# A change to a kernel

A Trainium2 kernel in raw Bass. Each change is traced through the code before it is run; then its result is given, and at the end why.

## The inputs

From the reference program:

~~~python
D_MODEL = 1024
BATCH = 1
SEQ = 256
DEPTH = 1
N_HEADS = 8
HEAD_DIM = 64
ATTN_WIDTH = N_HEADS * HEAD_DIM
MOBA_BLOCK = 256
MOBA_TOPK = 3
Q_CHUNK = 64
NUM_BUCKETS = 32
MAX_DISTANCE = 128
POOL_WINDOWS = (2, 4, 8, 16)
POOL_GROUPS = 4
POOL_GROUP_DIM = 128
POOL_WIDTH = POOL_GROUPS * POOL_GROUP_DIM
N_BRANCHES = 2
IN_COLS = 3 * ATTN_WIDTH + POOL_WIDTH + N_BRANCHES * D_MODEL
N_EXPERTS = 32
TOP_K = 4
D_EXPERT = D_MODEL
SWIGLU_LIMIT = 7.0
SWIGLU_ALPHA = 1.702
EXPERT_BLOCK = 128
PLE_DIM = 256
RMS_EPS = 1e-6
kernel_name = "hybrid_moba_pool_moe_block"
_drawn_inputs = setup_inputs
def setup_inputs(seed: int = 0) -> dict:
    key = jax.random.key(seed)
    ks = jax.random.split(key, 24)
    def nrm(k, shape, scale):
        return jax.random.normal(k, shape, jnp.float32) * scale
    D, E, F = D_MODEL, N_EXPERTS, D_EXPERT
    return {
        "x": nrm(ks[0], (BATCH, SEQ, D), 1.0),
        "p": nrm(ks[1], (DEPTH, BATCH, SEQ, PLE_DIM), 1.0),
        "rel_bias": nrm(ks[2], (NUM_BUCKETS, N_HEADS), 0.5),
        "norm_mix_g": 1.0 + nrm(ks[3], (DEPTH, D), 0.05),
        "w_in": nrm(ks[4], (DEPTH, D, IN_COLS), D ** -0.5),
        "pool_w": nrm(ks[5], (DEPTH, POOL_GROUPS, POOL_GROUP_DIM, POOL_GROUP_DIM), POOL_GROUP_DIM ** -0.5),
        "pool_scale": 1.0 + nrm(ks[6], (DEPTH, POOL_WIDTH), 0.1),
        "w_o_attn": nrm(ks[7], (DEPTH, ATTN_WIDTH, D), ATTN_WIDTH ** -0.5),
        "w_o_pool": nrm(ks[8], (DEPTH, POOL_WIDTH, D), POOL_WIDTH ** -0.5),
        "w_out": nrm(ks[9], (DEPTH, D, D), D ** -0.5),
        "norm_ffn_g": 1.0 + nrm(ks[10], (DEPTH, D), 0.05),
        "router_w": nrm(ks[11], (DEPTH, D, E), D ** -0.5),
        "router_b": nrm(ks[12], (DEPTH, E), 0.01),
        "w_gate_up": nrm(ks[13], (DEPTH, E, D, 2 * F), D ** -0.5),
        "b_gate_up": nrm(ks[14], (DEPTH, E, 2 * F), 0.02),
        "w_down": nrm(ks[15], (DEPTH, E, F, D), F ** -0.5),
        "b_down": nrm(ks[16], (DEPTH, E, D), 0.02),
        "norm_ple_g": 1.0 + nrm(ks[17], (DEPTH, D), 0.05),
        "w_ple_gate": nrm(ks[18], (DEPTH, D, D), D ** -0.5),
        "w_ple_proj": nrm(ks[19], (DEPTH, PLE_DIM, D), PLE_DIM ** -0.5),
        "norm_final_g": 1.0 + nrm(ks[20], (D,), 0.05),
    }
def setup_inputs(seed=0):
    import zlib
    import numpy as np
    out = dict(_drawn_inputs(seed))
    spreads = {}
    factors = {'router_b': 2.729, 'b_gate_up': 6.04, 'b_down': 6.945, 'norm_ple_g': 7.255}
    for name, (base, spread) in spreads.items():
        noise = np.random.default_rng([zlib.crc32(name.encode()), seed]).standard_normal(out[name].shape)
        drawn = base * np.exp(spread * noise) if base else spread * noise
        out[name] = __import__('jax').numpy.asarray(drawn.astype(out[name].dtype))
    for name, factor in factors.items():
        out[name] = (out[name] * factor).astype(out[name].dtype)
    return out
~~~

## The kernel

This version passes the check below. Parts that the changes do not touch are left out, as marked.

~~~python
import math
from contextlib import ExitStack
import numpy as np
import concourse.bass as bass
from concourse import mybir
P = 128
D = 1024
T = 256
TB = T // P
KD = D // P
HEADS = 8
DH = 64
AW = HEADS * DH
NW = 2 * D
BUCKETS = 32
MAX_DISTANCE = 128
WINDOWS = (2, 4, 8, 16)
GROUPS = len(WINDOWS)
E = 32
TOP_K = 4
SLOTS = 64
N_EXTRA = 16
LIMIT = 7.0
ALPHA = 1.702
PLE = 256
EPS = 1e-6
NEG = -3.0e38
BANK = 512
BLOCK = NW // KD
BLOCKS = (0, 1, 2, 3, 6, 7, 4, 5) + tuple(range(8, 16))
N_IN = len(BLOCKS)
UNSPLIT = 2
RAW, HI = 4, 3
PLACES = [(u % RAW, RAW + u % HI) for u in range(N_IN)] + [(7, 11), (8, 5), (9, 6), (10, 0)] \
    + [(1, 12), (2, 11), (3, 7), (4, 8)]
U_O, U_OUT = N_IN, N_IN + 4
C_MIX, C_FFN, C_PLE, C_POOL, C_RW, C_BGU = 0, 8, 16, 24, 28, 28 + KD * E
N_PACK = C_BGU + E * 16
ALU = mybir.AluOpType
ACT = mybir.ActivationFunctionType
AX = mybir.AxisListType.X
# ... lines 42 to 46 left out
    def __init__(self, eng, sem):
        self.eng, self.sem, self.n = eng, sem, 0
    def __call__(self, ins):
        ins.then_inc(self.sem, 1)
        self.n = self.n + 1
        self.eng.wait_ge(self.sem, self.n)
def wait_pos(eng, sem, value):
    if not isinstance(value, int) or value > 0:
        eng.wait_ge(sem, value)
def block_kernel(nc, x, x_t, p_t, pack, rel_bias, bucket_of, w_in, pool_w, w_o_attn, w_o_pool, w_out,
                 router_b, w_gate_up, w_down, b_down, w_ple_gate, w_ple_proj, norm_final_g, out):
    ctx = ExitStack()
    with ctx:
        def sb(name, shape, dt=F32):
            return ctx.enter_context(nc.sbuf_tensor(name, shape, dt))
        def sem(name):
            return ctx.enter_context(nc.semaphore(name))
        bias_rows = nc.dram_tensor("bias_rows", (HEADS, P, 384), F32).ap()
        def sb_split(name, *shape):
            at = (nc.sbuf_base + 31) // 32 * 32
            return sb(name, [P, *shape]), [
                nc.alloc_sbuf_tensor_at(f"{name}_split{i}", [P, NW], F32R, offset=at + 4 * NW * i)
                for i in range(math.prod(shape) // NW)]
        ring, ring_split = sb_split("ring", 20, NW)
# ... lines 71 to 130 left out
        wpp = ring[:, 4, :].rearrange("p (j n) -> p j n", j=2)
        pt_sb = ring[:, 5, 0:512].rearrange("p (j t) -> p j t", j=2)
# ... lines 133 to 136 left out
        def stat(a, n=1):
            return small[:, a:a + n]
        ps = ctx.enter_context(nc.psum_tensor("ps", [P, 8 * BANK], F32))
        def bank(b, n=1):
            return ps[:, b * BANK:(b + n) * BANK]
        s_xt = [sem(f"xt_landed{i}") for i in range(2)]
        s_norms, s_pack, s_pw, s_x, s_relb, s_rb, s_bd = (sem(n) for n in (
# ... lines 144 to 146 left out
        s_first = sem("first_half_unit_landed")
        s_win = [sem(f"w_in_landed{i}") for i in range(RAW)]
        s_wo = [sem(f"{n}_landed") for n in ("w_o_pool", "w_o_attn")]
        s_wout = [sem(f"wout_landed{i}") for i in range(2)]
        s_gu = [[sem(f"gu_landed{h}_{k}") for k in range(KD)] for h in range(2)]
        s_dn = [sem(f"down_landed{u}") for u in range(4)]
        s_dn_last = [sem(f"late_down_landed{u}") for u in range(4)]
        s_ple_proj, s_fg = sem("ple_proj_landed"), sem("final_g_landed")
        s_out = sem("out_stored")
        consts_made, eps_ready = sem("consts_made"), sem("eps_ready")
# ... lines 157 to 162 left out
        h_hi_ready, h_lo_ready = sem("h_hi_ready"), sem("h_lo_ready")
        unit_used, hi_ready, lo_ready = sem("w_in_unit_used"), sem("weight_hi_ready"), sem("weight_lo_ready")
        part_hi, last_lo_ready = sem("merged_hi_ready"), sem("last_weight_lo_ready")
        merged_full = sem("merged_full")
# ... lines 167 to 191 left out
        pickg_ready, selt_done, sel_ready = sem("pick_g_ready"), sem("sel_turned"), sem("sel_ready")
        gu_used, gu_out, gut_done, gut_read = (sem(n) for n in (
            "gu_used", "gu_evacuated", "gu_turned", "gu_turned_read"))
        glu_ready, sig_ready, hid_ready = sem("glu_ready"), sem("sigmoid_ready"), sem("hid_ready")
        dn_used, y_ready, scat_done, added = (sem(n) for n in ("down_used", "y_ready", "scatter_done", "added"))
        pproj_done, pproj_out = sem("ple_proj_done"), sem("ple_proj_evacuated")
        fin_sq, fin_sum, fin_sqrt, fin_rstd = (sem(n) for n in (
            "final_squares", "final_sum", "final_sqrt", "final_rstd"))
# ... lines 200 to 203 left out
        def two_chunks(w, u):
            return w[2 * u * P:(2 * u + 2) * P, :].rearrange("(j p) n -> p j n", p=P)
        def slot2(s):
            return ring[:, s, :].rearrange("p (j n) -> p j n", j=2)
        def landed(eng, u):
            if u < U_O:
                eng.wait_ge(s_win[u % RAW], 16 * (u // RAW + 1))
            elif u < U_OUT:
                eng.wait_ge(s_wo[(u - U_O) // 2], 32)
            else:
                eng.wait_ge(s_wout[(u - U_OUT) // 2], 32)
        def split_in(u):
            return u - UNSPLIT + 1
        def hi_of(u):
            return ring_split[PLACES[u][1]][:, :]
        def lo_of(u):
            return ring_split[PLACES[u][0]][:, :]
        @block.sync
        def _(sp):
            def load_gu(e, h, k, landed):
                src = w_gate_up[e] if isinstance(e, int) else w_gate_up[bass.ds(e, 1)].rearrange("o d f -> (o d) f")
                sp.dma_start(ring[:, 8 * h + k, :], src[k * P:(k + 1) * P, :]).then_inc(landed, 16)
            def load_down(e, u, landed):
                src = w_down[e] if isinstance(e, int) else w_down[bass.ds(e, 1)].rearrange("o d f -> (o d) f")
                sp.dma_start(slot2(16 + u), two_chunks(src, u)).then_inc(landed, 16)
            half = BLOCK * KD // 2
            for i in range(2):
                sp.dma_start(x_raw[:, 4 * i:4 * i + 4, :], x_t[4 * i * P:4 * (i + 1) * P, :]
                             .rearrange("(c p) t -> p c t", p=P)).then_inc(s_xt[i], 16)
                sp.dma_start(ring[:, 0, i * half:(i + 1) * half], w_in[BLOCKS[0], :, i * half:(i + 1) * half]
                             ).then_inc(s_win[0] if i else s_first, 16)
            def load_in(u):
                if u >= RAW:
                    sp.wait_ge(unit_used, u - RAW + 1)
                sp.dma_start(ring[:, PLACES[u][0], :], w_in[BLOCKS[u]]).then_inc(s_win[u % RAW], 16)
            for u in range(1, RAW):
                load_in(u)
            sp.dma_start(consts[:, C_RW:], pack[:, C_RW:]).then_inc(s_pack, 16)
            sp.dma_start(pw_sb, pool_w.rearrange("g c d -> c g d")).then_inc(s_pw, 16)
            sp.dma_start(rb_bc[:, :], router_b.partition_broadcast(P)).then_inc(s_rb, 16)
            sp.wait_ge(bias_copied, 1)
            sp.dma_start(bias_rows[:, :, :], bias_v.unsqueeze(1).to_broadcast([HEADS, P, 384])).then_inc(s_bias_out, 16)
            load_in(4)
            load_in(5)
            sp.wait_ge(s_bias_out, 16)
            for par in range(2):
                src = bass.AP(tensor=bias_rows.tensor, offset=par * P * 384 + P - 1,
                              ap=[[384 - 1, P], [2 * P * 384, 4], [1, T]])
                sp.dma_start(bias[:, 4 * par:4 * par + 4, :], src).then_inc(s_bias_in, 16)
            for u in range(6, N_IN):
                load_in(u)
                if u >= N_IN - 4:
                    i = u - (N_IN - 4)
                    sp.dma_start(slot2(PLACES[U_O + i][0]), two_chunks(*wo_units[i])).then_inc(s_wo[i // 2], 16)
            for i in range(4):
                sp.wait_ge(unit_used, min(N_IN - 2 + i, N_IN))
                sp.dma_start(ring[:, PLACES[U_OUT + i][0], :], w_out[i]).then_inc(s_wout[i // 2], 16)
            sp.dma_start(acc[:, :, :], x.rearrange("(b p) d -> p b d", p=P)).then_inc(s_x, 16)
# ... lines 262 to 288 left out
            for half in range(2):
                sp.dma_start(bd_half[half], b_down[:, half * BANK:(half + 1) * BANK]).then_inc(s_bd, 16)
            def next_gu(e, h, chunks=range(KD)):
                for k in chunks:
                    sp.wait_ge(gu_used, (e - 2) * KD + k + 1)
                    load_gu(e, h, k, s_gu[h][k])
            def next_down(e):
                for u in range(4):
                    sp.wait_ge(dn_used, (e - 1) * 4 + u + 1)
                    load_down(e, u, s_dn[u])
            GU_FIRST = 2
            def next_both(e, h):
                next_gu(e, h, range(GU_FIRST))
                next_down(e - 2)
                next_gu(e, h, range(GU_FIRST, KD))
            next_gu(2, 0)
            next_gu(3, 1)
            next_down(1)
            with sp.Fori(2, E // 2 - 1) as it:
                for h in range(2):
                    next_gu(2 * it + h, h)
                    next_down(2 * it + h - 2)
            for h in range(2):
                next_both(E - 2 + h, h)
            sp.wait_ge(gu_used, (E - 1) * KD)
            next_down(E - 2)
            for u in range(4):
                sp.dma_start(slot2(u), two_chunks(w_down[E - 1], u)).then_inc(s_dn_last[u], 16)
            sp.dma_start(pt_sb, p_t.rearrange("(j p) t -> p j t", p=P)).then_inc(s_ple_proj, 16)
            sp.dma_start(wpp, w_ple_proj.rearrange("(j p) n -> p j n", p=P)).then_inc(s_ple_proj, 16)
            for u in range(4):
                sp.wait_ge(dn_used, (E - 2) * 4 + u + 1)
                sp.dma_start(slot2(16 + u), two_chunks(w_ple_gate, u)).then_inc(s_dn[u], 16)
            sp.dma_start(fg_bc, norm_final_g.partition_broadcast(P)).then_inc(s_fg, 16)
            sp.wait_ge(lists_ready, 1)
            n_extra = sp.value_load(lists[0:1, 2 * N_EXTRA:2 * N_EXTRA + 1], min_val=0, max_val=N_EXTRA)
            with sp.If(n_extra > 0):
                with sp.Fori(0, n_extra) as i:
                    e = sp.value_load(lists[0:1, bass.ds(i, 1)], min_val=0, max_val=E - 1)
                    sp.wait_ge(gu_used, (i + E) * KD)
                    for k in range(KD):
                        load_gu(e, 1, k, s_gu[1][k])
                    sp.wait_ge(dn_used, (i + E) * 4)
                    for u in range(4):
                        src = w_down[bass.ds(e, 1)].rearrange("o d f -> (o d) f")
                        sp.dma_start(slot2(u), two_chunks(src, u)).then_inc(s_dn_last[u], 16)
            for b in range(TB):
                sp.wait_ge(fin_ready, 2 * b + 2)
                sp.dma_start(out[b * P:(b + 1) * P, :], gate_s[:, b, :]).then_inc(s_out, 16)
            sp.wait_ge(s_out, 32)
        @block.gpsimd
# ... lines 340 to 374 left out
        def _(act):
# ... lines 376 to 389 left out
            act.activation(h_hi, h_t, ACT.Copy).then_inc(h_hi_ready, 1)
            def hi(u):
                landed(act, u)
                if u < U_O:
                    wait_pos(act, unit_used, u - HI + 1)
                elif u < U_OUT:
                    wait_pos(act, unit_used, (0, 14, 15, 13)[u - U_O])
                elif u == U_OUT:
                    act.wait_ge(pv_done, 2)
                else:
                    act.wait_ge(po_done, 4)
                act.activation(hi_of(u), ring[:, PLACES[u][0], :], ACT.Copy).then_inc(hi_ready, 1)
            act.wait_ge(sumsq_done, 1)
            act.wait_ge(eps_ready, 1)
            act.activation(row256[:, :], bank(4)[:, 0:T], ACT.Sqrt, bias=stat(0), scale=1.0 / D).then_inc(rms_sqrt, 1)
            act.wait_ge(bias_mm, 1)
            act.wait_ge(consts_made, 2)
            act.activation(bias_v[:, 0:256], bank(5)[0:HEADS, 0:256], ACT.Copy).then_inc(bias_copied, 1)
            for u in range(UNSPLIT, 10):
                hi(u)
            act.wait_ge(unit_used, 8)
            act.wait_ge(col_ready, 1)
            for b in range(TB):
                act.activation(v_n[:, b, :], bank(4 + b), ACT.Copy, scale=stat(2 + b)).then_inc(v_out, 1)
            def g_sigmoid(i):
                act.wait_ge(g_scaled, i + 1)
                g2 = g_t[:, 2 * i:2 * i + 2, :].rearrange("p c t -> p (c t)")
                act.activation(g2, g2, ACT.Sigmoid).then_inc(g_out, 1)
            hi(10)
            for i in range(8):
                g_sigmoid(i)
                if i < 7:
                    hi(11 + i)
                if i == 4:
                    act.wait_ge(max_ready, 1)
                    for h in range(HEADS):
                        act.activation(prob1[:, h, :], prob1[:, h, :], ACT.Exp, bias=stat(40 + h),
                                       accum_out=stat(56 + h)).then_inc(exp_done, 1)
                    act.wait_ge(max_ready, 2)
                    for h in range(HEADS):
                        act.activation(prob0[:, h, :], prob0[:, h, :], ACT.Exp, bias=stat(48 + h),
                                       accum_out=stat(64 + h)).then_inc(exp_done, 1)
            for i in (8, 9):
                act.wait_ge(pooled_done, i - 7)
                for j in range(2):
                    g = 2 * (i - 8) + j
                    last = act.activation(pool2_hi[:, g, :], bank(6 + i % 2)[:, j * T:(j + 1) * T], ACT.Copy,
                                          scale=consts[:, C_POOL + g:C_POOL + g + 1])
                last.then_inc(g_out, 1)
            for i in range(0, 6, 2):
                act.wait_ge(probt_done, i + 1)
                act.activation(prob_t[:, 4 * i:4 * i + 4, :].rearrange("p j q -> p (j q)"), bank(i),
                               ACT.Copy).then_inc(probt_out, 1)
            hi(U_O + 2)
            act.wait_ge(probt_done, 6)
            for i in range(2):
                act.wait_ge(pv_done, i + 1)
                act.activation(attn_hi[:, 2 * i:2 * i + 2, :].rearrange("p c t -> p (c t)"), bank(6 + i),
                               ACT.Copy).then_inc(attn_hi_out, 1)
            for u in range(U_O + 3, U_OUT + 4):
                hi(u)
            for jj in range(4):
                act.wait_ge(merged_full, jj + 1)
                act.activation(merged_hi[:, 2 * jj:2 * jj + 2, :].rearrange("p c t -> p (c t)"),
                               mid[:, jj * BANK:(jj + 1) * BANK], ACT.Copy).then_inc(part_hi, 1)
            def squares(b, cols, at):
                act.activation(xg[:, :, :, :].rearrange("p a c s -> p (a c s)")[:, cols], acc[:, b, cols], ACT.Square,
                               accum_out=stat(at)).then_inc(sq_ready, 1)
            def root(b, of, bias):
                act.activation(stat(10 + b), stat(of), ACT.Sqrt, bias=stat(bias), scale=1.0 / D).then_inc(sqrt_ready, 1)
            def normed(b):
                act.wait_ge(rstd_ready, b + 1)
                act.activation(hfn[:, b, :], acc[:, b, :], ACT.Copy, scale=stat(12 + b)).then_inc(norm_ready, 1)
            def logits_evac(b):
                act.wait_ge(logits_mm, b + 1)
                act.activation(lt_sb[:, b, :], bank(b)[:, 0:P], ACT.Copy).then_inc(logits_out, 1)
            for n in range(2):
                for b in range(TB):
                    act.wait_ge(x1_ready, 2 * n + b + 1)
                    if n + b:
                        act.wait_ge(sq_ready, 2 * n + b)
                    squares(b, slice(n * BANK, (n + 1) * BANK), 8 + b if n else (1, 4)[b])
                    if n:
                        act.wait_ge(sq_ready, 3 + b)
# ... lines 474 to 484 left out
            def sigmoid_glu(n):
                act.wait_ge(glu_ready, n + 1)
                act.activation(sg, g_act, ACT.Sigmoid, scale=ALPHA).then_inc(sig_ready, 1)
            def evac_gu(n):
                act.wait_ge(gu_used, n * KD + KD)
                wait_pos(act, gut_done, n)
                act.activation(gu_sb[:, :], bank(0, 2), ACT.Copy).then_inc(gu_out, 1)
            def evac_sel(n):
                act.wait_ge(selt_done, n + 1)
                act.wait_ge(scat_done, 2 * n + 2)
                act.activation(sel[:, :], bank(4)[:, 0:T], ACT.Copy).then_inc(sel_ready, 1)
            def evac_y(n):
                act.wait_ge(dn_used, n * 4 + 4)
                wait_pos(act, scat_done, 2 * n + 2)
                act.activation(y_sb[:, :], bank(7), ACT.Copy).then_inc(y_ready, 1)
            def evac_gathered(n):
                act.wait_ge(gath_done, n + 1)
                wait_pos(act, xt_done, n)
                act.activation(spare[:, :], bank(6), ACT.Copy).then_inc(xn_ready, 1)
            def act_step(e):
                sigmoid_glu(e - 1)
                evac_gu(e)
                evac_gathered(e + 1)
                evac_sel(e - 1)
                evac_y(e - 1)
            act.wait_ge(gates_ready, 1)
            evac_gathered(0)
            act.wait_ge(gates_turned, 1)
            act.activation(gate_rows, bank(5)[0:E, 0:T], ACT.Copy).then_inc(gate_rows_ready, 1)
            evac_gu(0)
            act.wait_ge(lists_ready, 1)
            evac_gathered(1)
            act_step(1)
            with act.Fori(2, E - 1) as e:
                act_step(e)
            sigmoid_glu(E - 2)
            evac_gu(E - 1)
            evac_sel(E - 2)
            evac_y(E - 2)
            sigmoid_glu(E - 1)
            evac_y(E - 1)
            evac_sel(E - 1)
            def evac_ple_proj(i):
                act.wait_ge(pproj_done, i + 1)
                act.activation(pproj[:, i // 2, i % 2 * BANK:(i % 2 + 1) * BANK], bank(i), ACT.Copy).then_inc(pproj_out, 1)
            evac_ple_proj(0)
            act.wait_ge(lists_ready, 1)
            n_extra = act.value_load(lists[0:1, 2 * N_EXTRA:2 * N_EXTRA + 1], min_val=0, max_val=N_EXTRA)
            with act.If(n_extra > 0):
                with act.Fori(0, n_extra) as i:
                    n = i + E
                    evac_gathered(n)
                    evac_sel(n)
                    evac_gu(n)
                    sigmoid_glu(n)
                    evac_y(n)
            evac_ple_proj(1)
            evac_ple_proj(2)
            for b in range(TB):
                act.wait_ge(x2_ready, b + 1)
                act.wait_ge(sq_ready, 4 + b)
                squares(b, slice(0, D), 8 + b)
                if b == 0:
                    evac_ple_proj(3)
            for b in range(TB):
                act.wait_ge(sq_ready, 5 + b)
                root(b, 8 + b, 0)
            for b in range(TB):
                act.wait_ge(rstd_ready, 3 + b)
                for n in range(2):
                    act.wait_ge(gate_done, 2 * b + n + 1)
                    act.activation(gate_s[:, b, n * BANK:(n + 1) * BANK], bank(2 * b + n), ACT.Sigmoid,
                                   scale=stat(12 + b)).then_inc(gate_out, 1)
                act.activation(stat(60 + b), stat(0), ACT.Sqrt)
                for n in range(2):
                    act.wait_ge(x3_ready, 2 * b + n + 1)
                    act.activation(hfn[:, b, n * BANK:(n + 1) * BANK], acc[:, b, n * BANK:(n + 1) * BANK], ACT.Square,
                                   accum_out=stat(16 + 2 * b + n)).then_inc(fin_sq, 1)
                act.wait_ge(fin_sum, b + 1)
                act.activation(stat(72 + b), stat(74 + b), ACT.Sqrt, bias=stat(0), scale=1.0 / D).then_inc(fin_sqrt, 1)
                if b == 0:
                    act.activation(stat(62), stat(0), ACT.Sigmoid)
                act.wait_ge(fin_rstd, b + 1)
                act.activation(gate_s[:, b, BANK:D], gate_s[:, b, BANK:D], ACT.Copy,
                               scale=stat(76 + b)).then_inc(fin_ready, 1)
        @block.tensor
        def _(pe):
            def mm(o, l, r, start, stop, **kw):
                return pe.matmul(o, l, r, start=start, stop=stop, **kw)
            pe.wait_ge(consts_made, 2)
            def three(o, w_hi, w_lo, x_hi, x_lo, start, stop, act_first=False):
                for i, (w, x) in enumerate(((w_hi, x_hi), (w_hi, x_lo), (w_lo, x_hi))):
                    l, r = (x, w) if act_first else (w, x)
                    last = mm(o, l, r, start and i == 0, stop and i == 2)
                return last
            for k in range(KD):
                if k % 4 == 0:
                    pe.wait_ge(s_xt[k // 4], 16)
                    pe.wait_ge(s_win[0] if k else s_first, 16)
                pe.wait_ge(h_ready[k % 2], k // 2 + 1)
                for j in range(2):
                    last = mm(ps[:, j * T:(j + 1) * T], ring[:, 0, k * BLOCK + j * P:k * BLOCK + (j + 1) * P],
                              h_t[:, k, :], k == 0 and j == 0, k == KD - 1, skip_group_check=True)
            last.then_inc(unit_used, 1)
            pe.wait_ge(squares_added, 1)
            mm(bank(4)[:, 0:T], ones[:, :], x_ss, True, True).then_inc(sumsq_done, 1)
            pe.wait_ge(s_relb, 32)
            mm(bank(5)[0:HEADS, 0:T], relb[:, :], onehot, True, True).then_inc(bias_mm, 1)
            landed(pe, 1)
            for j in range(2):
                for k in range(KD):
                    last = mm(bank(1)[:, j * T:(j + 1) * T], ring[:, 1, k * BLOCK + j * P:k * BLOCK + (j + 1) * P],
                              h_t[:, k, :], k == 0, k == KD - 1)
            last.then_inc(unit_used, 1)
            pe.wait_ge(row_ready, 1)
            pe.wait_ge(bias_copied, 1)
# ... lines 601 to 603 left out
            def columns_unit(u, b):
                pe.wait_ge(lo_ready, split_in(u))
                for j in range(2):
                    for k in range(KD):
                        at = slice(k * BLOCK + j * P, k * BLOCK + (j + 1) * P)
                        last = three(bank(b)[:, j * T:(j + 1) * T], hi_of(u)[:, at], lo_of(u)[:, at],
                                     h_hi[:, k, :], h_lo[:, k, :], k == 0, k == KD - 1)
                return last.then_inc(unit_used, 1)
            pe.wait_ge(h_lo_ready, 1)
            for u, b in ((2, 2), (3, 3), (4, 6), (5, 7)):
                columns_unit(u, b)
            pe.wait_ge(col_ready, 1)
            for u in (6, 7):
                pe.wait_ge(lo_ready, split_in(u))
                for b in range(TB):
                    for k in range(KD):
                        at, t = slice(k * BLOCK, (k + 1) * BLOCK), slice(b * P, (b + 1) * P)
                        last = three(bank(4 + b)[:, (u - 6) * BLOCK:(u - 5) * BLOCK], hi_of(u)[:, at], lo_of(u)[:, at],
                                     h_hi[:, k, t], h_lo[:, k, t], k == 0, k == KD - 1, True)
                last.then_inc(unit_used, 1)
            def g_pair(i):
                if i >= 2:
                    pe.wait_ge(g_scaled, i - 1)
                columns_unit(8 + i, 6 + i % 2)
# ... lines 628 to 631 left out
            for c in range(4):
                for h in range(2):
                    hp, r = 4 * h + c, slice(h * DH, (h + 1) * DH)
                    last = mm(ps[:, hp * T:(hp + 1) * T], q_t[r, c, P:T], k_t[r, c, :], True, True)
            last.then_inc(scores_done, 1)
            pe.wait_ge(v_out, 2)
            for c in range(4):
                for h in range(2):
                    hp, r = 4 * h + c, slice(h * DH, (h + 1) * DH)
                    last = mm(ps[:, 4 * BANK + hp * P:4 * BANK + (hp + 1) * P], q_t[r, c, 0:P], k_t[r, c, 0:P],
                              True, True)
            last.then_inc(scores_done, 1)
# ... lines 644 to 673 left out
            for which, hi_in, lo_in, first, done in ((0, pool2_hi, pool2_lo, 0, po_done),
                                                     (1, attn_hi, attn_lo, 4, ao_done)):
                pe.wait_ge(attn_out if which else pool_lo_out, 2)
                pe.wait_ge(lo_ready, split_in(U_O + 2 * which + 1))
                for jj in range(4):
                    for j in range(2):
# ... lines 680 to 686 left out
            def turn_x(b, chunks):
                for c in chunks:
                    last = pe.transpose(bank(4 + 2 * b, 2)[:, c * P:(c + 1) * P], acc[:, b, c * P:(c + 1) * P],
                                        ident[:, :])
                last.then_inc(turned, 1)
# ... lines 692 to 704 left out
            def logits_t(b, chunks):
                for c in chunks:
                    q = c % 4
                    last = mm(bank(b)[E * q:E * (q + 1), 0:P], rw[:, c, :], hf_t[b][:, c, :], c < 4, c >= 4)
                if c == KD - 1:
                    last.then_inc(logits_mm, 1)
            def logits(b):
                pe.wait_ge(logits_out, b + 1)
                pe.transpose(bank(b)[:, P:2 * P], lt_sb[:, b, :], ident[:, :]).then_inc(logits_done, 1)
# ... lines 714 to 739 left out
            pe.wait_ge(chosen_ready, 2)
            mm(bank(2)[:, E:2 * E], tri[:, :], chosen[:, 1, :], False, True).then_inc(rank_done, 1)
            def gather(n, h, scattered):
                pe.wait_ge(pick_ready, n + 1)
                wait_pos(pe, added, 2 * scattered)
                wait_pos(pe, xg_ready, n)
                for b in range(TB):
                    for half in range(2):
                        last = mm(bank(6)[SLOTS * half:SLOTS * (half + 1), :], pick[:, h, b, :],
                                  hfn[:, b, half * BANK:(half + 1) * BANK], b == 0, b == TB - 1)
                last.then_inc(gath_done, 1)
            def turn_gathered(n):
                pe.wait_ge(xn_ready, n + 1)
                for c in range(4):
                    last = pe.transpose(bank(6)[:, c * P:(c + 1) * P], spare[:, c * P:(c + 1) * P], ident[:, :])
                last.then_inc(xt_done, 1)
            def turn_sel(n, scattered):
                pe.wait_ge(pickg_ready, n + 1)
                pe.wait_ge(added, 2 * scattered)
                for b in range(TB):
                    last = pe.transpose(bank(4)[:, b * P:(b + 1) * P],
                                        pick_g[:, b, :, :].rearrange("p a s -> p (a s)"), ident[:, :])
                last.then_inc(selt_done, 1)
            def gate_up(n, h, landed):
                pe.wait_ge(xg_ready, n + 1)
                wait_pos(pe, gu_out, n)
                for k in range(KD):
                    pe.wait_ge(s_gu[h][k], landed)
                    for q in range(4):
                        half = slice(SLOTS * (q % 2), SLOTS * (q % 2 + 1))
                        last = mm(bank(q // 2)[half, :], xg[:, h, k, :], ring[:, 8 * h + k, q * BANK:(q + 1) * BANK],
                                  k == 0, k == KD - 1)
                    last.then_inc(gu_used, 1)
            def down(n, scattered, landed, first=16, arrivals=s_dn):
                pe.wait_ge(hid_ready, n + 1)
                wait_pos(pe, added, 2 * scattered)
                hid4 = hid.rearrange("p (b q a s) -> p b q a s", b=2, q=2, a=2)
                for u in range(4):
                    pe.wait_ge(arrivals[u], landed)
                    for j in range(2):
                        k = 2 * u + j
                        for half in range(2):
                            last = mm(bank(7)[SLOTS * half:SLOTS * (half + 1), :], hid4[:, k // 4, k % 2, k // 2 % 2, :],
                                      slot2(first + u)[:, j, half * BANK:(half + 1) * BANK], k == 0, k == KD - 1)
                    last.then_inc(dn_used, 1)
            def turn_gu(n):
                pe.wait_ge(gu_out, n + 1)
                wait_pos(pe, gut_read, n)
                pairs = gu_sb[:, :].rearrange("p (t r k) -> p t r k", t=4, k=2)
                for kind in range(2):
                    for t in range(4):
                        last = pe.transpose(bank(2 + kind)[:, t * P:(t + 1) * P], pairs[:, t, :, kind], ident[:, :])
                last.then_inc(gut_done, 1)
            def scatter(n, scattered, gathered):
                pe.wait_ge(y_ready, n + 1)
                pe.wait_ge(sel_ready, n + 1)
                pe.wait_ge(added, 2 * scattered)
                for b in range(TB):
                    if b == 1:
                        pe.wait_ge(xg_ready, gathered)
                    for half in range(2):
                        r = slice(SLOTS * half, SLOTS * (half + 1))
                        last = mm(bank(4 + 2 * b + half), sel[r, b * P:(b + 1) * P], y_sb[r, :], True, True)
                    last.then_inc(scat_done, 1)
            pe.wait_ge(norm_ready, 2)
            gather(0, 0, 0)
            mm(bank(3)[0:1, 0:E], ones[:, 0:1], chosen[:, 0, :], True, False)
            mm(bank(3)[0:1, 0:E], ones[:, 0:1], chosen[:, 1, :], False, True).then_inc(count_done, 1)
            pe.wait_ge(gates_ready, 1)
            for b in range(TB):
# ... lines 810 to 820 left out
            for b in range(TB):
                for half in range(2):
                    last = mm(bank(4 + 2 * b + half), gate_rows[:, b * P:(b + 1) * P], bd_half[half], True, True)
                last.then_inc(scat_done, 1)
            def pe_step(e, h, gu_landed):
                gate_up(e, h, gu_landed)
                gather(e + 1, 1 - h, e)
                turn_sel(e - 1, e)
                down(e - 1, e, e * 16)
                turn_gathered(e + 1)
                turn_gu(e)
                scatter(e - 1, e, e + 2)
            pe_step(1, 1, 16)
            with pe.Fori(1, E // 2 - 1) as it:
                for h in range(2):
                    pe_step(2 * it + h, h, it * 16 + 16)
            pe_step(E - 2, 0, 8 * E)
            gate_up(E - 1, 1, 8 * E)
            turn_sel(E - 2, E - 1)
            down(E - 2, E - 1, 16 * (E - 1))
            turn_gu(E - 1)
            scatter(E - 2, E - 1, E)
            down(E - 1, E, 16, 0, s_dn_last)
            turn_sel(E - 1, E)
            def ple_proj(b, n):
                for k in range(2):
                    last = mm(bank(2 * b + n), pt_sb[:, k, b * P:(b + 1) * P], wpp[:, k, n * BANK:(n + 1) * BANK],
                              k == 0, k == 1)
                last.then_inc(pproj_done, 1)
            pe.wait_ge(s_ple_proj, 32)
            ple_proj(0, 0)
            scatter(E - 1, E, E)
            pe.wait_ge(lists_ready, 1)
            n_extra = pe.value_load(lists[0:1, 2 * N_EXTRA:2 * N_EXTRA + 1], min_val=0, max_val=N_EXTRA)
            with pe.If(n_extra > 0):
                with pe.Fori(0, n_extra) as i:
                    n = i + E
                    gather(n, 1, n + 1)
                    turn_sel(n, n + 1)
                    turn_gathered(n)
                    pe.wait_ge(pproj_out, 1)
                    gate_up(n, 1, i * 16 + (E // 2 + 1) * 16)
                    turn_gu(n)
                    down(n, n + 1, i * 16 + 32, 0, s_dn_last)
                    scatter(n, n + 1, n + 1)
            ple_proj(0, 1)
            ple_proj(1, 0)
            pe.wait_ge(x2_ready, 1)
            turn_x(0, range(KD))
            ple_proj(1, 1)
            for b in range(TB):
                pe.wait_ge(turned_out, 5 + b)
                for n in range(2):
                    pe.wait_ge(pproj_out, 2 * b + n + 1)
                    for k in range(KD):
                        pe.wait_ge(s_dn[k // 2], 16 * E)
                        last = mm(bank(2 * b + n), hp_t[:, k, b, :], wpg[:, k, n * BANK:(n + 1) * BANK],
                                  k == 0, k == KD - 1)
                    last.then_inc(gate_done, 1)
                    if b == 0 and n == 0:
                        pe.wait_ge(x2_ready, 2)
                        turn_x(1, range(KD))
        @block.vector
        def _(dve):
            chain = Chain(dve, dve_chain)
            tt, ts, stt = dve.tensor_tensor, dve.tensor_scalar, dve.scalar_tensor_tensor
            dve.memset(stat(0), EPS).then_inc(eps_ready, 1)
            dve.wait_ge(s_norms, 16)
            for c in range(1, KD, 2):
                dve.wait_ge(s_xt[c // 4], 16)
                ts(h_t[:, c, :], x_raw[:, c, :], consts[:, C_MIX + c:C_MIX + c + 1], None,
# ... lines 892 to 898 left out
            def lo(u):
                dve.wait_ge(hi_ready, split_in(u))
                tt(lo_of(u), ring[:, PLACES[u][0], :], hi_of(u).bitcast(F32), ALU.subtract).then_inc(lo_ready, 1)
# ... lines 902 to 911 left out
            def times_rstd(out, b):
                return tt(out, bank(b).rearrange("p (c t) -> p c t", c=2), rstd2, ALU.mult)
            dve.wait_ge(row_ready, 1)
            for j in range(2):
                dve.wait_ge(unit_used, 1 + j)
                times_rstd(q_t[:, 2 * j:2 * j + 2, :], j).then_inc(qk_out, 1)
                lo(3 + j)
            for j in range(2):
                dve.wait_ge(unit_used, 3 + j)
                times_rstd(k_t[:, 2 * j:2 * j + 2, :], 2 + j).then_inc(qk_out, 1)
                lo(5 + j)
            for j in range(2):
                dve.wait_ge(unit_used, 5 + j)
                times_rstd(u_t[:, 2 * j:2 * j + 2, :], 6 + j).then_inc(u_out, 1)
                lo(7 + j)
            lo(9)
            lo(10)
            def scale_g(i):
                dve.wait_ge(unit_used, 9 + i)
                times_rstd(g_t[:, 2 * i:2 * i + 2, :], 6 + i % 2).then_inc(g_scaled, 1)
            def masked_scores(i, prob, src, bs):
                dve.wait_ge(s_bias_in, 32)
                dve.wait_ge(scores_done, i + 1)
                chain(stt(out=prob, in0=src.rearrange("p (h k) -> p h k", h=HEADS), scalar=DH ** -0.5, in1=bs,
                          op0=ALU.mult, op1=ALU.add))
            def maxima(i, prob):
                chain(dve.tensor_reduce(stat(24 + 8 * i, 8), prob, AX, ALU.max))
                ts(stat(40 + 8 * i, 8), stat(24 + 8 * i, 8), -1.0, None, ALU.mult).then_inc(max_ready, 1)
            def over_sums(i, prob):
                dve.wait_ge(exp_done, 8 + 8 * i)
                chain(dve.reciprocal(stat(24 + 8 * i, 8), stat(56 + 8 * i, 8)))
                tt(prob, prob, stat(24 + 8 * i, 8).unsqueeze(2).to_broadcast([P, HEADS, prob.shape[2]]),
                   ALU.mult).then_inc(prob_ready, 1)
            for i in range(8):
                scale_g(i)
                if i < 5:
                    lo(11 + i)
                if i == 2:
                    masked_scores(0, prob1, ps[:, 0:4 * BANK], bias)
                if i == 3:
                    maxima(0, prob1)
                if i == 4:
                    masked_scores(1, prob0, ps[:, 4 * BANK:6 * BANK], bias[:, :, P:T])
                    maxima(1, prob0)
                if i == 6:
                    over_sums(0, prob1)
                    over_sums(1, prob0)
            lo(U_O)
            for i in range(2):
                dve.wait_ge(g_out, 9 + i)
                for j in range(2):
                    g = 2 * i + j
                    last = stt(out=pool2_lo[:, g, :], in0=bank(6 + i)[:, j * T:(j + 1) * T],
                               scalar=consts[:, C_POOL + g:C_POOL + g + 1], in1=pool2_hi[:, g, :].bitcast(F32),
                               op0=ALU.mult, op1=ALU.subtract)
                last.then_inc(pool_lo_out, 1)
            for i in range(1, 6, 2):
                dve.wait_ge(probt_done, i + 1)
                dve.tensor_copy(prob_t[:, 4 * i:4 * i + 4, :].rearrange("p j q -> p (j q)"),
                                bank(i)).then_inc(probt_out, 1)
            lo(U_O + 1)
            lo(U_O + 2)
            for i in range(2):
                dve.wait_ge(attn_hi_out, i + 1)
                tt(attn_lo[:, 2 * i:2 * i + 2, :].rearrange("p c t -> p (c t)"), bank(6 + i),
                   attn_hi[:, 2 * i:2 * i + 2, :].rearrange("p c t -> p (c t)").bitcast(F32),
                   ALU.subtract).then_inc(attn_out, 1)
            lo(U_O + 3)
            dve.wait_ge(g_out, 10)
            for jj in range(4):
                dve.wait_ge(po_done, jj + 1)
                m = mid[:, jj * BANK:(jj + 1) * BANK]
                chain(tt(m, bank(jj), g_t[:, 8 + 2 * jj:10 + 2 * jj, :].rearrange("p c t -> p (c t)"), ALU.mult))
                if jj == 0:
                    lo(U_OUT)
            lo(U_OUT + 1)
            for jj in range(4):
                dve.wait_ge(ao_done, jj + 1)
                m = mid[:, jj * BANK:(jj + 1) * BANK]
                chain(tt(branch, bank(4 + jj), g_t[:, 2 * jj:2 * jj + 2, :].rearrange("p c t -> p (c t)"),
                         ALU.mult))
# ... lines 993 to 999 left out
            def turned_evac(n, b, col, view, first=0, chunks=KD):
                dve.wait_ge(turned, n + 1)
                tt(view[:, first:first + chunks, :],
                   bank(4 + 2 * b, 2).rearrange("p (c t) -> p c t", c=KD)[:, first:first + chunks, :],
                   consts[:, col + first:col + first + chunks].unsqueeze(2).to_broadcast([P, chunks, P]),
                   ALU.mult).then_inc(turned_out, 1)
            def make_rstd(n, b):
                dve.wait_ge(sqrt_ready, n + 1)
                dve.reciprocal(stat(12 + b), stat(10 + b)).then_inc(rstd_ready, 1)
                dve.wait_ge(rstd_ready, n + 1)
# ... lines 1010 to 1026 left out
            def add_piece(b, n):
                cols = slice(n * BANK, (n + 1) * BANK)
                dve.wait_ge(wout_done, 2 * n + b + 1)
                tt(acc[:, b, cols], acc[:, b, cols], bank(2 * b + n), ALU.add).then_inc(x1_ready, 1)
# ... lines 1031 to 1048 left out
            def column(table, e):
                one = table[:, :, e:e + 1] if isinstance(e, int) else table[:, :, bass.ds(e, 1)]
                return one.to_broadcast([P, TB, SLOTS])
            def make_pick(n, h, e, gathered, first=0):
                wait_pos(dve, gath_done, gathered)
                slots = iota1[:, 0:SLOTS] if isinstance(first, int) else iota1[:, bass.ds(first, SLOTS)]
                tt(pick[:, h, :, :], slots.unsqueeze(1).to_broadcast([P, TB, SLOTS]), column(rank1, e),
                   ALU.is_equal).then_inc(pick_ready, 1)
            def make_pick_g(n, h, e):
                wait_pos(dve, selt_done, n)
                dve.wait_ge(pick_ready, n + 1)
                for a in range(2):
                    ins = tt(pick_g[:, :, a, :], pick[:, h, :, :], column(gates, e), ALU.mult)
                ins.then_inc(pickg_ready, 1)
            def xg_evac(n, h, served):
                dve.wait_ge(xt_done, n + 1)
                wait_pos(dve, gu_used, served * KD)
                tt(xg[:, h, :, :].rearrange("p (a c) s -> p a c s", a=2),
                   bank(6).rearrange("p (c a s) -> p a c s", c=4, a=2),
                   consts[:, C_FFN:C_FFN + KD].rearrange("p (a c) -> p a c", a=2).unsqueeze(3)
                   .to_broadcast([P, 2, 4, SLOTS]), ALU.mult).then_inc(xg_ready, 1)
            bgu = consts[:, C_BGU:C_BGU + 16 * E].rearrange("p (e k t) -> p e k t", e=E, k=2)
            def expert_bias(e, kind):
                one = bgu[:, e, kind, :] if isinstance(e, int) else \
                    bgu[:, bass.ds(e, 1), kind, :].rearrange("p o t -> p (o t)")
                return one.unsqueeze(2).to_broadcast([P, 8, SLOTS])
            def swiglu(n, e):
                def tiles(x):
                    return x.rearrange("p (t s) -> p t s", s=SLOTS)
                dve.wait_ge(gut_done, n + 1)
                chain(tt(tiles(g_act), tiles(bank(2)), expert_bias(e, 0), ALU.add))
                ts(g_act, g_act, LIMIT, None, ALU.min).then_inc(glu_ready, 1)
                tt(tiles(l_act), tiles(bank(3)), expert_bias(e, 1), ALU.add).then_inc(gut_read, 1)
                dve.wait_ge(gut_read, n + 1)
                chain(ts(l_act, l_act, LIMIT, -LIMIT, ALU.min, ALU.max))
                dve.wait_ge(glu_ready, n + 1)
# ... lines 1085 to 1089 left out
            def add_back(j):
                for b in range(TB):
                    dve.wait_ge(scat_done, 2 * j + b + 1)
                    tt(acc[:, b, :], acc[:, b, :], bank(4 + 2 * b, 2), ALU.add).then_inc(added, 1)
# ... lines 1094 to 1129 left out
            def dve_step(e, h):
                swiglu(e - 1, e - 1)
                add_back(e - 1)
                make_pick(e + 1, 1 - h, e + 1, e)
                xg_evac(e + 1, 1 - h, e)
                make_pick_g(e, h, e)
# ... lines 1136 to 1172 left out
            for b in range(TB):
                for n in range(2):
                    cols = slice(n * BANK, (n + 1) * BANK)
                    dve.wait_ge(gate_out, 2 * b + n + 1)
                    dve.wait_ge(pproj_out, 2 * b + n + 1)
                    chain(tt(gate_s[:, b, cols], gate_s[:, b, cols], pproj[:, b, cols], ALU.mult))
                    tt(acc[:, b, cols], acc[:, b, cols], gate_s[:, b, cols], ALU.add).then_inc(x3_ready, 1)
# ... lines 1180 to 1185 left out
                dve.wait_ge(fin_rstd, b + 1)
                ts(gate_s[:, b, 0:BANK], gate_s[:, b, 0:BANK], stat(76 + b), None, ALU.mult).then_inc(fin_ready, 1)
def kernel(**inputs):
    from concourse import bacc
    from concourse.bass_utils import run_bass_kernel_spmd
    def f(name, *shape):
        return np.ascontiguousarray(inputs[name]).reshape(shape)
# ... lines 1193 to 1214 left out
    args = {n: nc.dram_tensor(f"in_{n}", a.shape, mybir.dt.from_np(a.dtype), kind="ExternalInput").ap()
            for n, a in arrays.items()}
    out = nc.dram_tensor("out_0", (T, D), F32, kind="ExternalOutput").ap()
# ... lines 1218 to 1221 left out
~~~

## The check

Each version is built for the chip and then run in the instruction-level simulator with its race detector on. The run must end, and the outputs must be finite and agree with the reference within bounds. A version can fail by a data race, a semaphore race, a deadlock, NaN or inf, wrong values, a read of memory that it has not written, or a refusal by the build. The simulator fills memory that was never written with NaN and refuses most reads of bytes that still belong to an earlier tile.

## Change 1, to the kernel above

~~~diff
--- before.py
+++ after.py
@@ -234,7 +234,7 @@
                              ).then_inc(s_win[0] if i else s_first, 16)
             def load_in(u):
                 if u >= RAW:
-                    sp.wait_ge(unit_used, u - RAW + 1)
+                    sp.wait_ge(unit_used, u - RAW + (1 if u < 7 else 0))
                 sp.dma_start(ring[:, PLACES[u][0], :], w_in[BLOCKS[u]]).then_inc(s_win[u % RAW], 16)
             for u in range(1, RAW):
                 load_in(u)
~~~

### Trace

1. The diff has one hunk, in `load_in(u)` on the sync queue. For `u < 7` the wait stays at `unit_used >= u - 3`; for `u >= 7` it becomes `unit_used >= u - 4`. It governs the DMA into `ring[:, PLACES[u][0], :]`, slot `u % 4`, which increments `s_win[u % RAW]` by 16. No shape, bank or space changes.

2. Values by hand. u=4: 1, u=5: 2, u=6: 3, all as before. u=7: formerly 4, now 3. u=8: formerly 5, now 4. u=11: formerly 8, now 7. u=15: formerly 12, now 11. `range(1, RAW)` never enters the branch, so units 1 to 3 are unaffected.

3. What does each value of `unit_used` mean? PE increments once after unit 0, once after unit 1, then once in each `columns_unit(u, b)` for u = 2, 3, 4, 5, once for units 6 and 7, and then for 8 onward. A value of n therefore says that units 0 to n-1 are finished. The Trainium skill's TensorE page says matmuls complete in program order, so the increment on the last matmul of a unit covers that unit and nothing later.

4. Who uses slot 3 before unit 7 arrives? Unit 3 landed there. ACT reads it in `act.activation(hi_of(u), ring[:, PLACES[u][0], :], ACT.Copy)`. DVE overwrites it in place in `tt(lo_of(u), ring[:, PLACES[u][0], :], ...)`, because `lo_of(3)` is `ring_split[PLACES[3][0]]`, the same bytes through the float32r name. PE then reads `lo_of(3)[:, at]` in all sixteen (j, k) steps of `columns_unit(3, 3)`. The slot is thus free only at `unit_used >= 4`.

5. Can the DMA of unit 7 start earlier? Queue order on sync is `load_in(5)`, `wait_ge(s_bias_out, 16)`, two bias DMAs, `load_in(6)` at 3, `load_in(7)` at 3. Once `load_in(6)` has passed, `load_in(7)` has no further wait, since u=6 is below `N_IN - 4` and nothing lies between them. PE has just signalled unit 2 and goes straight on to unit 3, waiting only for `lo_ready >= 2`.

6. Does another chain order unit 3 before this DMA? `s_bias_out` comes from the store of `bias_rows`, which depends on `bias_copied`; that depends on the bias matmul, issued before unit 1. The bias reads only increment `s_bias_in`, which sync does not wait for here. DVE issues `lo(3)` after its wait for `unit_used >= 1`, but `unit_used >= 3` needs only `lo_ready >= 1`, that is `lo(2)`. Nothing printed carries `lo(3)`, `hi(3)` or PE's reads of unit 3 back to sync. The question ends in a conflict: a DMA write of slot 3 against PE's reads of the same bytes, unordered.

7. A middle trip and the last. u=8 waits for 4, so unit 4 in slot 0 may still be read by `columns_unit(4, 6)`. u=11 waits for 7 while unit 7 in slot 3 may be in use for `bank(4 + b)`. u=15 waits for 11 while unit 11 is only next. Every changed trip is one unit early.

8. Does the semaphore `s_win[3]` suffer as well? Unit 3 takes it to 16 and unit 7 to 32. `landed(act, 3)` waits for 16. Formerly `unit_used >= 4` implied that this wait had passed; now 3 does not. Increments of unit 7 could on paper help meet the wait for 16, a hazard the skill's DMA page describes for two DMAs in flight on one semaphore. In time, though, `hi(3)` needs only `unit_used >= 1` and unit 3 was loaded in the opening group, so this wait is normally long past. This fault is real on paper and secondary; the DMA's write also precedes its own increments.

9. Neighbours. The `w_o` loads into slots 7 to 10 follow `load_in(12)` to `load_in(15)` and move one unit earlier; what else occupies those slots is partly in left-out lines, so nothing is charged to them. The `w_out` loads keep their own waits, 14, 15, 16, 16. No wait got larger, so no new deadlock arises. Operands stay legal.

10. Weighing. The missing order at u=7 holds on every schedule, and the overlap is likely in time too, since PE enters unit 3 as the DMA is released. Wrong values might follow if the new block landed before the reads ended, but the detector should meet the unordered slot accesses first. The semaphore hazard on `s_win` ranks behind it. The forecast is a data race on the `ring` slot reused by unit 7.

Verdict before the run: it fails with a data race (chance of passing: 3 in 100).

### Result

The version failed with a data race.

~~~text
RaceCondition: Single-core race (core 0)
WRITE(ring) without proper synchronization with prior op READ(ring_split3_52) which is PE instruction #87, but this WRITE is only synchronized with PE instructions through #84. The current op is SDMA packets on HWDGE queue of SP (qSPDynamicHW) engines 0,1,2,3,4,5,6,7,8,9,10,11,12,13,14,15 (#16 on engine 0).
Prior Instruction I-1123 :  PE Matmult out=[dt.float32@ps_set+1536:[[4096, 128], [1, 256]]] in=[dt.float32r@acc_split0_69_set:[[2048, 128], [1, 256]], dt.float32r@ring_split3_52_set:[[2048, 128], [1, 128]]] start_tensor_calc=False stop_tensor_calc=False tile_size=(128, 128) tile_position=(0, 0) 
Current Instruction I-97 :  SP DMACopy wait:S[w_in_unit_used]>=3 out=[dt.float32@ring_set+6144:[[40960, 128], [1, 2048]]] in=[dt.float32@in_w_in_set+1310720:[[2048, 128], [1, 2048]]] queue=qSPDynamicHW mode=Copy oob_is_err=True cce_op=AluOpType.bypass single_packet=False ant_dge_precooked=True  update:S[w_in_landed3]+=16
  Fil
~~~

## Trying a fix

Steps 4 and 5 found it: `load_in(7)` writes slot 3, offset 6144, at `w_in_unit_used`>=3, while PE #87 reads `ring_split3` for bank 3 and the wait covers PE only through #84. The message is cut. An early load needs a signal after the last `lo_of` read, at every changed trip.

~~~diff
--- before.py
+++ after.py
@@ -164,4 +164,5 @@
         unit_used, hi_ready, lo_ready = sem("w_in_unit_used"), sem("weight_hi_ready"), sem("weight_lo_ready")
         part_hi, last_lo_ready = sem("merged_hi_ready"), sem("last_weight_lo_ready")
+        raw_free = sem("w_in_raw_slot_free")
         merged_full = sem("merged_full")
         v_out = sem("v_evacuated")
@@ -236,4 +237,6 @@
                 if u >= RAW:
                     sp.wait_ge(unit_used, u - RAW + (1 if u < 7 else 0))
+                    if u >= 7:
+                        sp.wait_ge(raw_free, split_in(u - RAW))
                 sp.dma_start(ring[:, PLACES[u][0], :], w_in[BLOCKS[u]]).then_inc(s_win[u % RAW], 16)
             for u in range(1, RAW):
@@ -255,4 +258,5 @@
                 if u >= N_IN - 4:
                     i = u - (N_IN - 4)
+                    sp.wait_ge(unit_used, u - RAW + 1)
                     sp.dma_start(slot2(PLACES[U_O + i][0]), two_chunks(*wo_units[i])).then_inc(s_wo[i // 2], 16)
             for i in range(4):
@@ -602,11 +606,21 @@
                 last = pe.transpose(bank(5)[:, b * P:(b + 1) * P], row256[:, b * P:(b + 1) * P], ident[:, :])
             last.then_inc(row_turned, 1)
+            def products(o, u, first, width, t, lo_ahead, act_first=False):
+                steps = [(k, i) for k in range(KD) for i in range(3)]
+                if lo_ahead:
+                    steps.sort(key=lambda s: s[1] != 2)
+                for n, (k, i) in enumerate(steps):
+                    at = slice(k * BLOCK + first, k * BLOCK + first + width)
+                    w = lo_of(u)[:, at] if i == 2 else hi_of(u)[:, at]
+                    x = h_lo[:, k, t] if i == 1 else h_hi[:, k, t]
+                    l, r = (x, w) if act_first else (w, x)
+                    last = mm(o, l, r, n == 0, n == 3 * KD - 1)
+                    if lo_ahead and n == KD - 1:
+                        last.then_inc(raw_free, 1)
+                return last
             def columns_unit(u, b):
                 pe.wait_ge(lo_ready, split_in(u))
                 for j in range(2):
-                    for k in range(KD):
-                        at = slice(k * BLOCK + j * P, k * BLOCK + (j + 1) * P)
-                        last = three(bank(b)[:, j * T:(j + 1) * T], hi_of(u)[:, at], lo_of(u)[:, at],
-                                     h_hi[:, k, :], h_lo[:, k, :], k == 0, k == KD - 1)
+                    last = products(bank(b)[:, j * T:(j + 1) * T], u, j * P, P, slice(0, T), j == 1)
                 return last.then_inc(unit_used, 1)
             pe.wait_ge(h_lo_ready, 1)
@@ -617,8 +631,6 @@
                 pe.wait_ge(lo_ready, split_in(u))
                 for b in range(TB):
-                    for k in range(KD):
-                        at, t = slice(k * BLOCK, (k + 1) * BLOCK), slice(b * P, (b + 1) * P)
-                        last = three(bank(4 + b)[:, (u - 6) * BLOCK:(u - 5) * BLOCK], hi_of(u)[:, at], lo_of(u)[:, at],
-                                     h_hi[:, k, t], h_lo[:, k, t], k == 0, k == KD - 1, True)
+                    last = products(bank(4 + b)[:, (u - 6) * BLOCK:(u - 5) * BLOCK], u, 0, BLOCK,
+                                    slice(b * P, (b + 1) * P), b == TB - 1, True)
                 last.then_inc(unit_used, 1)
             def g_pair(i):
~~~

In the last half of each split unit, PE now does all eight `lo_of` products first and the eighth raises `raw_free`; the remaining sixteen read only `hi_of`. Each `load_in(u)` from 7 waits for that count, so the slot and its `s_win` are both ordered, still before `unit_used` reaches u - 3. The `w_o` loads keep their old order through a separate wait. Accumulation groups stay whole; summation order changes slightly. One semaphore is added, and left-out lines are the main risk. Chance of passing: 88 in 100.

The patched version passed the check.

The run confirms that `raw_free`, raised after the last `lo_of` read of unit u - 4, orders each load from u = 7; the patched version was not run on a chip. This cures the fault and keeps the load ahead of the old count, which takes in that unit's last sixteen products. The lowered `unit_used` wait is now redundant. The added wait before the `w_o` loads keeps their old order; what occupies slots 7 to 10 before them rests partly on left-out lines, and no run tested whether the wait is needed.

## Why change 1 failed

The rule comes from the code: a raw slot is free only after the last read of its previous user, unit u - 4, whose low part, from unit 2 on, lies in the same bytes. Before the change, `unit_used` >= u - 3 protected it, since that count includes unit u - 4's last matmul. A lower count is enough only beside a signal that follows the last `lo_of` read.

A chip can be harmed too. The Trainium skill's DMA page says semaphore waits happen on the issuing sequencer before dispatch, so once 3 is reached nothing holds the transfer back from the low part of the weights, which 16 of unit 3's 48 matmuls read from slot 3. How often the overlap spoils values was not run.

The trace in hindsight. The forecast was right, and steps 4 to 6 decided it. The result settles that the missing order at u = 7 is real and is what the checker reports first.

Step 3, "once for units 6 and 7", miscounts if taken as one: `last.then_inc(unit_used, 1)` stands inside `for u in (6, 7)`, so there are two increments, as the step's own conclusion requires.

Step 8's second fault, on `s_win[3]`, was not reported. The patched version does not have it: `raw_free` >= 2 implies that PE had read `lo_of(3)`, hence `lo(3)`, `hi(3)` and ACT's wait for 16 had passed. Step 6 claims only the printed lines; step 9 leaves the occupants of slots 7 to 10 open, and the patched version keeps their old count.

To carry over. When a reuse wait on a ring of slots is lowered, compute for each changed trip which unit last used that slot under every name for its bytes, in-place results included, and check that the awaited count, or another awaited signal, covers that unit's last access, read or write.
